# A change to a kernel

A Trainium2 kernel in Tile. Each change is traced through the code before it is run; then its result is given, and at the end why.

## The inputs

From the reference program:

~~~python
D_MODEL = 1024
BATCH = 1
SEQ = 256
DEPTH = 1
CHUNK = 64
D_CONV = D_MODEL
CONV_WIDTH = 31
D_SGU = D_MODEL
SGU_BLOCK = 128
SGU_GROUPS = 8
SGU_GROUP_DIM = D_SGU // SGU_GROUPS
D_IN = 2 * D_CONV + 2 * D_SGU + 2 * D_MODEL
SPLITS = (D_CONV, 2 * D_CONV, 2 * D_CONV + 2 * D_SGU, 2 * D_CONV + 2 * D_SGU + D_MODEL)
N_EXPERTS = 32
TOP_K = 4
D_EXPERT = D_MODEL
SWIGLU_LIMIT = 7.0
SWIGLU_ALPHA = 1.702
MOE_BLOCK = 128
LN_EPS = 1e-5
DEEPNORM_ALPHA = float((2 * DEPTH) ** 0.25)
DEEPNORM_BETA = float((8 * DEPTH) ** -0.25)
RET_WIDTH = D_MODEL
RET_HEADS = 8
RET_HEAD_DIM = RET_WIDTH // RET_HEADS
RET_CHUNK = 128
ROPE_BASE = 10000.0
LRU_WIDTH = D_MODEL
LRU_BLOCKS = 8
LRU_BLOCK_DIM = LRU_WIDTH // LRU_BLOCKS
LRU_C = 8.0
CONV_WIDTH_2 = 4
MIX_WIDTH = RET_WIDTH + LRU_WIDTH
IN_SPLITS = (RET_WIDTH, 2 * RET_WIDTH, 3 * RET_WIDTH, 4 * RET_WIDTH, 4 * RET_WIDTH + LRU_WIDTH)
IN_WIDTH = 4 * RET_WIDTH + 2 * LRU_WIDTH
NORM_EPS = 1e-6
DEPTH_3 = 2
N_MIXERS = 2
def setup_inputs(seed=0):
    out = dict(first_inputs(seed))
    for name, value in second_inputs(seed + 1).items():
        if name != "x":
            out[name + "_2"] = value
    for name, value in third_inputs(seed + 2).items():
        if name != "x":
            out[name + "_3"] = value
    return out
def setup_inputs(seed=0):
    import zlib
    import numpy as np
    out = dict(_drawn_inputs(seed))
    spreads = {}
    factors = {'b_in': 6.262,
     'conv_b': 8.0,
     'ln_a_g': 7.749,
     'ln_a_b': 8.0,
     'b_a': 8.0,
     'ln_v_g': 8.0,
     'ln_v_b': 8.0,
     'b_s': 4.489,
     'b_b': 8.0,
     'b_out': 3.607,
     'b_router': 7.708,
     'b_gu': 5.667,
     'b_dn': 8.0,
     'conv_b_2': 2.85,
     'gate_a_b_2': 33.825,
     'gate_x_b_2': 8.0,
     'gla_norm_3': 5.39,
     'gla_head_gain_3': 37.019,
     's5_norm_3': 48.888,
     's5_lam_re_3': 64.0,
     's5_lam_im_3': 32.232,
     's5_log_dt_3': 32.832,
     's5_b_re_3': 45.808,
     's5_b_im_3': 45.088,
     's5_c_re_3': 44.368,
     's5_c_im_3': 45.592,
     's5_b_glu_3': 59.282,
     'final_norm_3': 30.79}
    for name, (base, spread) in spreads.items():
        noise = np.random.default_rng([zlib.crc32(name.encode()), seed]).standard_normal(out[name].shape)
        drawn = base * np.exp(spread * noise) if base else spread * noise
        out[name] = __import__('jax').numpy.asarray(drawn.astype(out[name].dtype))
    for name, factor in factors.items():
        out[name] = (out[name] * factor).astype(out[name].dtype)
    return out
~~~

## The kernel

This version passes the check below. Parts that the changes do not touch are left out, as marked.

~~~python
import math
from contextlib import ExitStack
import numpy as np
import concourse.bass as bass
import concourse.tile as tile
from concourse import mybir
from concourse.masks import make_identity
F32 = mybir.dt.float32
F32R = mybir.dt.float32r
I32 = mybir.dt.int32
U32 = mybir.dt.uint32
AF = mybir.ActivationFunctionType
# ... lines 13 to 16 left out
P = 128
T = 256
D = 1024
NE = 32
ALPHA = float(2 ** 0.25)
LN_EPS = 1e-5
# ... lines 23 to 38 left out
for _n, _c in (("c", 8), ("b_in", 48), ("conv_w", 31 * 8), ("conv_b", 8), ("ln_a_g", 8), ("ln_a_b", 8),
               ("b_a", 8), ("b_b", 8), ("norm_in_g", 8), ("conv_w_2", 32), ("conv_b_2", 8),
# ... lines 41 to 43 left out
ROWS = ("b_v", "ln_v_g", "ln_v_b", "b_out", "post1_g", "post1_b", "post2_g", "post2_b",
# ... lines 45 to 47 left out
class Stream:
    def __init__(self, K, ctx, name, plan, nw, nh, side, wp=None):
        self.K, self.plan, self.nw, self.ahead = K, plan, nw, nh - 1
        self.wp = wp or ctx.enter_context(K.tc.tile_pool(name=f"wp_{name}", bufs=nw, side=side, reuse_waits="tile"))
        self.hl = ctx.enter_context(K.tc.tile_pool(name=f"hl_{name}", bufs=nh, side=side, reuse_waits="tile"))
# ... lines 53 to 56 left out
    def load(self):
        K, plan = self.K, self.plan
        while len(self.tiles) < len(plan) and len(self.tiles) < self.used + self.nw:
# ... lines 60 to 62 left out
            for rows, src in srcs:
# ... lines 64 to 69 left out
                K.nc.sync.dma_start(o, src)
# ... lines 71 to 80 left out
    def split(self, into=None):
        K, nc = self.K, self.K.nc
# ... lines 83 to 94 left out
        if into is None:
            hi = self.hl.tile([P, 2, 512], F32R, tag="wh", name="wh")
            lo = self.hl.tile([P, 2, 512], F32R, tag="wl", name="wl")
# ... lines 98 to 100 left out
        K.lo_engine().tensor_sub(lo, w[:, k0:k0 + 2], hi.bitcast(F32))
# ... lines 102 to 114 left out
class Kern:
    def __init__(self, tc, I, out):
        self.tc, self.nc, self.I, self.out = tc, tc.nc, I, out
# ... lines 118 to 121 left out
    def tick(self):
        for item in list(self.bg):
            gen, n = item
            for _ in range(n):
# ... lines 126 to 130 left out
    def finish(self, item):
        if item in self.bg:
            self.bg.remove(item)
            for _ in item[0]:
# ... lines 135 to 139 left out
    def setup(self, ctx):
        tc, nc, I = self.tc, self.nc, self.I
        self.cst = ctx.enter_context(tc.tile_pool(name="cst", bufs=1))
        self.sm = ctx.enter_context(tc.tile_pool(name="sm", bufs=2))
# ... lines 144 to 148 left out
        self.ident = self.cst.tile([P, P], F32, name="ident")
        make_identity(nc, self.ident)
# ... lines 151 to 155 left out
        nc.gpsimd.memset(self.epsln, LN_EPS)
    def V(self, name, i=None):
        o, n = PV[name]
        if i is None:
            return self.pv[:, o:o + n]
        return self.pv[:, o + i:o + i + 1]
# ... lines 162 to 172 left out
    def dense_tok(self, xs, nk, evac):
        nc = self.nc
        ps = [self.pd.tile([P, 512], F32, tag="pd", name="pt") for _ in range(2)]
# ... lines 176 to 190 left out
        ps = self.tr_banks()
        self.tr_part(ps, xs, 0, nk, nk)
        self.tr_evac(ps, evac, pair)
    def tr_banks(self):
        return [self.pd.tile([P, 2, T], F32, tag="pd", name="pt") for _ in range(2)]
# ... lines 196 to 210 left out
    def tr_evac(self, ps, evac, pair=False):
# ... lines 212 to 217 left out
    def rstd(self, var, eps, scale=None, n=1, r=None):
        nc = self.nc
        if r is None:
            v = self.sm.tile([P, n], F32, tag=f"rv{n}", name="rv")
        else:
            v = r
        if scale is None:
            nc.vector.tensor_scalar(v, var, eps, None, op0=ALU.add)
        else:
            nc.vector.tensor_scalar(v, var, scale, eps, op0=ALU.mult, op1=ALU.add)
        if r is None:
            r = self.sm.tile([P, n], F32, tag=f"rs{n}", name="rs")
        nc.gpsimd.tensor_tensor(r, v, self.half[:, :n], op=ALU.pow)
        return r
    def ln_rows(self, src, dst, eps=LN_EPS):
        nc = self.nc
        st = self.sm.tile([P, 2, 6], F32, tag="bst", name="bst")
        for h in range(2):
            nc.vector.bn_stats(st[:, h], src[:, h * 512:(h + 1) * 512])
        mv = self.sm.tile([P, 2], F32, tag="bmv", name="bmv")
        nc.vector.bn_aggr(mv, st.rearrange("p a b -> p (a b)"))
        r = self.rstd(mv[:, 1:2], eps)
        nc.vector.tensor_scalar(dst, src, mv[:, 0:1], r, op0=ALU.subtract, op1=ALU.mult)
    def square(self, src, scr, half, t):
        with self.tc.high_priority(offset=400):
            return self.nc.scalar.activation(scr, src, AF.Square, scale=D ** -0.5, accum_out=self.ss[:, half, t:t + 1])
    def mean_squares(self):
        self.ss = self.sm.tile([P, 2, 2], F32, tag="ss", name="ss")
        return self.ss
    def root(self, v, name):
        r = self.sm.tile([P, 2], F32, tag=name, name=name)
        with self.tc.high_priority(offset=400):
            self.last_root = self.nc.gpsimd.tensor_tensor(r, v, self.half[:, :2], op=ALU.pow)
        return r
    def rms_r(self, ss):
        v = self.sm.tile([P, 2], F32, tag="msv", name="msv")
        with self.tc.high_priority(offset=400):
            self.nc.vector.scalar_tensor_tensor(v, ss[:, 0], EPS, ss[:, 1], op0=ALU.add, op1=ALU.add)
        return v
    def diagonal(self, r):
# ... lines 258 to 264 stand in the diff
            bufs = {None: self.nb4, "a8": self.n8}.get(tag)
        t = (pool or self.ap).tile([P, n], F32, tag=tag or "b4", name=name, bufs=bufs)
        (eng or self.nc.scalar).dma_start(t, bass.AP(tensor=src_row.tensor, offset=src_row.offset, ap=[[0, P], [1, n]]))
        return t
    def rowb(self, name, **kw):
        i = ROWS.index(name)
        return self.bcast(self.I["rows"][i], name=name, **kw)
    def to_T(self, xn, xh, xl, g=None, diag=None):
        nc = self.nc
        for k in range(0, 8, 2):
            ps = self.px.tile([P, 2, T], F32, tag="px", name="tp")
            for q in range(2):
                for t in range(2):
                    o, i_ = ps[:, q, t * P:(t + 1) * P], xn[:, t, (k + q) * P:(k + q + 1) * P]
                    if diag is None:
                        nc.tensor.transpose(o, i_, self.ident)
                    else:
                        nc.tensor.matmul(o, i_, diag[:, t], start=True, stop=True)
            for q in range(2):
                kk = k + q
                oh, ol = xh[:, kk], xl[:, kk]
                gg = g(kk) if g is not None else 1.0
                nc.scalar.activation(oh, ps[:, q], AF.Copy, scale=gg)
                if g is None:
                    nc.vector.tensor_sub(ol, ps[:, q], oh.bitcast(F32))
                else:
                    nc.vector.scalar_tensor_tensor(ol, ps[:, q], gg, oh.bitcast(F32), op0=ALU.mult, op1=ALU.subtract)
    def block1(self, ctx):
        nc, I = self.nc, self.I
# ... lines 294 to 335 left out
        def mod_T(row):
            pt = self.px.tile([P, 4, P], F32, tag="px", name="pmt")
            for q in range(4):
                nc.tensor.transpose(pt[:, q], row[:, q * P:(q + 1) * P], self.ident)
# ... lines 340 to 344 left out
        for k in range(0, 8, 2):
            ps = self.px.tile([P, 2, T], F32, tag="px", name="tp")
            for q in range(2):
                for t in range(2):
                    nc.tensor.transpose(ps[:, q, t * P:(t + 1) * P], xn[:, t, (k + q) * P:(k + q + 1) * P], self.ident)
# ... lines 350 to 357 left out
        hh = self.a8("hh", F32R)
        hl = self.a8("hl", F32R)
        for k in range(8):
            sc, sh = modT[:, 8 + k:9 + k], modT[:, k:k + 1]
            v = self.ap.tile([P, T], F32, tag="tv", name="tv")
            nc.scalar.activation(hh[:, k], xnT[:, k], AF.Identity, scale=sc, bias=sh)
            nc.vector.tensor_scalar(v, xnT[:, k], sc, sh, op0=ALU.mult, op1=ALU.add)
            (nc.gpsimd if k % 2 else nc.vector).tensor_sub(hl[:, k], v, hh[:, k].bitcast(F32))
        hs = [(hh, hl, 0)]
# ... lines 367 to 378 left out
        for n in range(2):
            def ev_val(m, ps, n=n):
                c = 4 * n + m
                nc.scalar.activation(yap[:, c, 30:], ps, AF.Identity, bias=self.V("b_in", c))
            def ev_gate(m, ps, n=n):
                c = 4 * n + m
                s = self.ap.tile([P, T], F32, tag="tv", name="sg")
                nc.scalar.activation(s, ps, AF.Sigmoid, bias=self.V("b_in", 8 + c))
                nc.vector.tensor_mul(yap[:, c, 30:], yap[:, c, 30:], s)
            self.dense_tr(hs, 8, ev_val)
            self.dense_tr(hs, 8, ev_gate)
# ... lines 390 to 396 left out
        for n in range(2):
# ... lines 398 to 401 left out
            self.dense_tok(hs, 8, ev_v)
# ... lines 403 to 407 left out
        for n in range(2):
            def ev_u(m, ps, n=n):
                c = 4 * n + m
                nc.scalar.activation(u[:, c], ps, AF.Gelu, bias=self.V("b_in", 16 + c))
            self.dense_tr(hs, 8, ev_u)
# ... lines 413 to 434 left out
        for (dst, base) in ((ga, 32), (gb, 40)):
            for n in range(2):
                def ev_g(m, ps, n=n, dst=dst, base=base):
                    c = 4 * n + m
                    nc.scalar.activation(dst[:, c], ps, AF.Sigmoid, bias=self.V("b_in", base + c))
                self.dense_tr(hs, 8, ev_g)
# ... lines 441 to 445 left out
        def conv_norm():
# ... lines 447 to 450 left out
            nc.scalar.activation(mean, pm, AF.Copy, scale=1.0 / D)
            sq = self.a8("sq")
            for k in range(0, 8, 4):
                nc.vector.tensor_sub(conv[:, k:k + 4], conv[:, k:k + 4], mean[:, None, :].to_broadcast([P, 4, T]))
                nc.scalar.activation(sq[:, k:k + 4], conv[:, k:k + 4], AF.Square)
            yield
            pvv = self.px.tile([P, T], F32, tag="px", name="pvar")
            for k in range(8):
                nc.tensor.matmul(pvv, self.ones, sq[:, k], start=k == 0, stop=k == 7)
            r = self.rsqrt_wide(pvv, 1.0 / D, self.epsln)
            yield
            for k in range(0, 8, 2):
                nc.vector.tensor_mul(conv[:, k:k + 2], conv[:, k:k + 2], r[:, None, :].to_broadcast([P, 2, T]))
                for kk in (k, k + 1):
                    t1 = self.ap.tile([P, T], F32, tag="tv", name="ya")
                    nc.scalar.activation(t1, conv[:, kk], AF.Silu, scale=self.V("ln_a_g", kk), bias=self.V("ln_a_b", kk))
# ... lines 467 to 498 left out
        p1g, p1b = p1[:, 0], p1[:, 1]
        rr = self.a8("rr", shape=(P, 2, D))
        rrT = self.a8("rrT")
        st = [self.sm.tile([P, 2, 6], F32, tag="bst", name="bst") for _ in range(2)]
        def ev_o(t, ps, n):
            s = slice(n * 512, (n + 1) * 512)
            nc.vector.tensor_mul(rr[:, t, s], ps, g1b[:, s])
            nc.vector.tensor_add(rr[:, t, s], rr[:, t, s], xb[:, t, s])
            nc.vector.bn_stats(st[t][:, n], rr[:, t, s])
        def turn(t, n):
            ps = self.px.tile([P, 4, P], F32, tag="px", name="tp")
            for q in range(4):
                nc.tensor.transpose(ps[:, q], rr[:, t, (4 * n + q) * P:(4 * n + q + 1) * P], self.ident)
# ... lines 512 to 523 left out
        hl = self.ws.parts
        for t in range(2):
            ps = self.pd.tile([P, 512], F32, tag="pd", name="pt")
            for k in range(8):
                hi, lo = hl[k // 2]
# ... lines 529 to 537 left out
            self.first_norms(t, rr, st[t], p1g, p1b)
# ... lines 539 to 542 left out
    def route_setup(self):
        nc, I, rt = self.nc, self.I, self.rt
# ... lines 545 to 547 left out
        br = rt.tile([1, NE], F32, name="br")
        nc.sync.dma_start(br, I["b_router"])
        self.w1 = rt.tile([P, 8, NE], F32, name="w1")
# ... lines 551 to 562 left out
        self.rc = rt.tile([P, 4, NE], F32, name="rc")
        nc.vector.tensor_copy(self.rc, pc)
        iot = self.iot = rt.tile([P, P], F32, name="iot")
        nc.gpsimd.iota(iot, pattern=[[1, P]], base=0, channel_multiplier=0, allow_small_or_imprecise_dtypes=True)
        icol = self.icol = rt.tile([P, 1], F32, name="icol")
        nc.gpsimd.iota(icol, pattern=[[0, 1]], base=0, channel_multiplier=1, allow_small_or_imprecise_dtypes=True)
        self.tri = rt.tile([P, P], F32, name="tri")
        nc.vector.tensor_scalar(self.tri, iot, icol, None, op0=ALU.is_gt)
        self.id4 = rt.tile([P, NE], F32, name="id4")
        nc.vector.tensor_reduce(self.id4, self.ident.rearrange("p (j e) -> p e j", j=4), axis=AX.X, op=ALU.add)
        keyb = self.keyb = rt.tile([NE, NE + 1], F32, name="keyb")
        nc.gpsimd.tensor_scalar(keyb[:, 0:NE], iot[:NE, :NE], -1.0, None, op0=ALU.mult)
        nc.gpsimd.tensor_scalar(keyb[:, NE:], icol[:NE], -1.0, None, op0=ALU.mult)
        nc.gpsimd.memset(keyb[:, 0:1], 65536.0)
        nc.gpsimd.memset(keyb[0:1, NE:], 65536.0)
        self.capr = rt.tile([1, NE], F32, name="capr")
        for r0, r1, cp in CLASSES:
            nc.gpsimd.memset(self.capr[:, r0:r1], float(cp))
        self.s1, self.s2 = {}, {}
    def first_norms(self, t, rr, st, p1g, p1b):
        nc, x, rt = self.nc, self.xres, self.rt
        mv = rt.tile([P, 2], F32, name=f"mv1{t}")
# ... lines 585 to 602 stand in the diff
        self.s2[t] = mv, self.rstd(mv[:, 1:2], LN_EPS, r=rt.tile([P, 1], F32, name=f"r2{t}"))
    def logits(self, rrT):
        nc, rt = self.nc, self.rt
        pl = self.px.tile([P, 2, P], F32, tag="px", name="pl")
        for t in range(2):
            for h in range(2):
                for j in range(4):
                    k = 4 * h + j
                    nc.tensor.matmul(pl[32 * j:32 * j + 32, t], self.w1[:, k], rrT[:, k, t * P:(t + 1) * P],
                                     start=h == 0, stop=h == 1)
        part = self.ap.tile([P, 2, P], F32, tag="tv", name="part")
        lg = self.lg = rt.tile([P, 2, NE], F32, name="lg")
# ... lines 615 to 618 left out
        with self.tc.issue_after(self.last_stats.ins):
            for t in range(2):
                (m1, r1), (m2, r2) = self.s1[t], self.s2[t]
                o = lg[:, t]
                co = rt.tile([P, 2], F32, name=f"co{t}")
# ... lines 624 to 631 left out
    def ln_pair(self, src, st, dst=None):
        nc = self.nc
        dst = src if dst is None else dst
        mv = self.sm.tile([P, 2, 2], F32, tag="bmv2", name="bmv2")
        for t in range(2):
            nc.vector.bn_aggr(mv[:, t], st[t].rearrange("p a b -> p (a b)"))
        r = self.rstd(mv[:, :, 1], LN_EPS, n=2)
        nm = self.sm.tile([P, 1], F32, tag="nmr", name="nmr")
        nc.vector.scalar_tensor_tensor(nm, mv[:, 1, 0:1], -1.0, r[:, 1:2], op0=ALU.mult, op1=ALU.mult)
        nc.scalar.activation(dst[:, 1], src[:, 1], AF.Identity, scale=r[:, 1:2], bias=nm)
        nc.vector.tensor_scalar(dst[:, 0], src[:, 0], mv[:, 0, 0:1], r[:, 0:1], op0=ALU.subtract, op1=ALU.mult)
    def moe(self, ctx):
        tc, nc, I = self.tc, self.nc, self.I
        mp = ctx.enter_context(tc.tile_pool(name="moe", bufs=1, side="right", reuse_waits="tile"))
# ... lines 646 to 648 left out
        x1 = self.xres
# ... lines 650 to 666 left out
        for t in range(2):
            mv, r = self.s2[t]
            if t:
                nb = self.sm.tile([P, 1], F32, tag="nmr", name="nmr")
                nc.vector.scalar_tensor_tensor(nb, mv[:, 0:1], -1.0, r, op0=ALU.mult, op1=ALU.mult)
                nc.scalar.activation(h2[:, t], x1[:, t], AF.Identity, scale=r, bias=nb)
            else:
                nc.vector.tensor_scalar(h2[:, t], x1[:, t], mv[:, 0:1], r, op0=ALU.subtract, op1=ALU.mult)
        def transposed(t):
            o = m2.tile([P, 8, P], F32, tag="xg", name="h2T")
            for k0 in range(0, 8, 4):
                ps = self.px.tile([P, 4, P], F32, tag="px", name="tp")
                for q in range(4):
                    nc.tensor.transpose(ps[:, q], h2[:, t, (k0 + q) * P:(k0 + q + 1) * P], self.ident)
# ... lines 681 to 683 left out
        def modulate(o, i, k):
            if k % 2:
                nc.vector.tensor_scalar(o, i, sc2(k), sh2(k), op0=ALU.mult, op1=ALU.add)
            else:
                nc.scalar.activation(o, i, AF.Identity, scale=sc2(k), bias=sh2(k))
# ... lines 689 to 704 left out
        A = mp.tile([P, 2, NE], F32, name="A")
# ... lines 706 to 730 left out
        def scatter(pos, ws, J):
# ... lines 732 to 737 left out
            for t in range(2):
                nc.tensor.transpose(pt[:, t], cw[:, t], self.ident)
# ... lines 740 to 767 left out
        with tc.issue_after(got_ids.ins):
            nc.vector.tensor_scalar(nm, mx[:, :, 0], -1.0, None, op0=ALU.mult)
            for t in range(2):
                nc.scalar.activation(ex[:, t], mx[:, t, 0:4], AF.Exp, bias=nm[:, t:t + 1], accum_out=sme[:, t:t + 1])
# ... lines 772 to 784 left out
        for i in range(2):
            for t in range(2):
                nc.tensor.transpose(pt[:, i, t], PW[:, i, t], self.ident)
        nc.scalar.activation(PWT, pt, AF.Copy)
        ps = self.px.tile([P, 2, 2, NE], F32, tag="px", name="paws")
# ... lines 790 to 803 left out
        def gate_up(r, J, xg, tg, ahead=None):
            M, Wd = P // J, E1 // J
            npt = max(1, 4 // J)
            ps = [self.pd.tile([P, 512], F32, tag="pd", name="pgu") for _ in range(npt)]
# ... lines 808 to 829 left out
        def swiglu(J, pairs):
# ... lines 831 to 833 left out
            for i, (pg, pu) in enumerate(pairs):
# ... lines 835 to 838 left out
                nc.scalar.activation(sg, g, AF.Sigmoid, scale=1.702)
# ... lines 840 to 844 left out
        def down_product(J, act, td):
# ... lines 846 to 848 left out
            for h0 in range(0, nh, 4):
                n = min(4, nh - h0)
                pt = self.px.tile([P, n, P], F32, tag="px", name="pat")
                for h in range(n):
                    nc.tensor.transpose(pt[:, h], act[:, (h0 + h) * P:(h0 + h + 1) * P], self.ident)
                nc.scalar.activation(aT[:, h0:h0 + n], pt, AF.Copy)
            po = [self.px.tile([P, 512], F32, tag="px", name="po") for _ in range(2)]
# ... lines 856 to 862 left out
        def down(r, J, act, td, cT, gain=None):
            po = down_product(J, act, td)
            ob = m2.tile([P, 2, 512], F32, tag="act", name="ob", bufs=3)
            for n in range(2):
                if gain is None:
                    nc.scalar.activation(ob[:, n], po[n], AF.Copy)
                else:
                    nc.vector.tensor_mul(ob[:, n], po[n], gain[:, n * 512:(n + 1) * 512])
            for n in range(2):
                for t in range(2):
                    pc = self.px.tile([P, 512], F32, tag="px", name="pcmb")
                    nc.tensor.matmul(pc, cT[:, t], ob[:, n], start=True, stop=True)
                    yo = y[:, t, n * 512:(n + 1) * 512]
                    if r == 0:
# ... lines 877 to 885 stand in the diff
            if r == 0:
                tg, dn = tg0, dn0
            else:
                e = nc.sync.value_load(ids[0:1, r:r + 1], min_val=0, max_val=NE - 1)
                tg, dn = weights(lambda a: a[bass.ds(e, 1)].rearrange("a b p k n -> (a b) p k n" if len(a.shape) == 5
                                                                     else "a b p n -> (a b) p n"))
            if i:
                xg, cT = gq
# ... lines 894 to 904 left out
            if i == NE - 2:
                rows = [o for _ in range(2) for o in
# ... lines 907 to 912 left out
                g2b, p2g, p2b, bdn = rows
                bias_down(bdn[:NE])
                for t in range(2):
                    nc.gpsimd.tensor_mul(y[:, t], y[:, t], g2b)
                    nc.vector.scalar_tensor_tensor(y[:, t], x1[:, t], ALPHA, y[:, t], op0=ALU.mult, op1=ALU.add)
        over = nc.values_load(self.ovi[0:1, 0:1], min_val=0, max_val=NE)
        with tc.If(over > 0):
# ... lines 920 to 926 left out
            for t in range(2):
                nc.tensor.transpose(pt[:, t], ov[:, t], self.ident)
            nc.tensor.transpose(pt[:, 2, 0:NE], R, self.ident[:NE, :NE])
# ... lines 930 to 954 left out
            with tc.For_i(0, over, 1) as j:
                eid = self.sm.tile([1, 1], I32, tag="eid", name="eid")
# ... lines 957 to 959 left out
                wcol = self.sm.tile([P, 2], F32, tag="wcol", name="wcol")
# ... lines 961 to 968 left out
                for t in range(2):
                    hT = transposed(t)
                    ps = [self.pd.tile([P, 512], F32, tag="pd", name="pgu") for _ in range(4)]
# ... lines 972 to 974 left out
                        for i in range(4):
                            nc.tensor.matmul(ps[i], hT[:, k], tg[k][:, 0, i * 512:(i + 1) * 512],
                                             start=False, stop=k == 7)
                    act = swiglu(1, [(ps[0], ps[2]), (ps[1], ps[3])])
                    po = down_product(1, act, td)
                    for n in range(2):
                        yo = y[:, t, n * 512:(n + 1) * 512]
                        ob = m2.tile([P, 512], F32, tag="g", name="ob")
# ... lines 983 to 1000 stand in the diff
        (lo_eng or nc.vector).tensor_sub(ol, src, oh.bitcast(F32))
    def plan_block2(self):
        a, b = self.I["w_in_2"], self.I["w_out_2"]
        return dense(a, 0, 1, 6, 7, 2, 3, 4, 5, 10, 11, 8, 9) + dense(b, (0, 1), (0, 0), (1, 1), (1, 0))
    def plan_gla(self):
        c, d = self.I["gla_w_in"], self.I["gla_w_out"]
        return [("r", self.I["gla_w_r"])] + dense(c, 2, 3, 4, 5, 0, 1, 6, 7, 8, 9) \
            + dense(d, (0, 0), (0, 1), (1, 0), (1, 1))
    def block2(self, ctx):
        tc, nc, I = self.tc, self.nc, self.I
# ... lines 1011 to 1020 stand in the diff
        nc.scalar.activation(ab, lam, AF.Abs)
        nc.scalar.activation(e, ab, AF.Exp, scale=-1.0)
        nc.vector.tensor_scalar(s, e, 2.0, None, op0=ALU.add)
        nc.vector.reciprocal(s, s)
        nc.vector.tensor_mul(s, s, e)
        nc.vector.tensor_mul(s2, s, s)
        nc.vector.tensor_scalar(p_, s2, 1.0 / 17, None, op0=ALU.mult)
        for c in (15, 13, 11, 9, 7, 5, 3):
# ... lines 1029 to 1041 left out
        hs = [(hh, hl, 0)]
        if self.s5_pool is not None:
# ... lines 1044 to 1048 left out
        for n in range(2):
# ... lines 1050 to 1057 left out
            self.dense_tr(hs, 8, ev_x)
# ... lines 1059 to 1062 left out
        def recurrence():
            for n in range(8):
# ... lines 1065 to 1067 left out
                nc.scalar.activation(rg[:, n], ps[:, 0], AF.Sigmoid, bias=self.V("gate_a_b", n))
                sig = nc.scalar.activation(ig[:, n], ps[:, 1], AF.Sigmoid, bias=self.V("gate_x_b", n))
                nc.gpsimd.tensor_mul(ig[:, n], ig[:, n], xc[:, n])
                yield
            for n in range(8):
                with tc.issue_after(sig.ins):
                    nc.scalar.activation(a[:, n], rg[:, n], AF.Exp, scale=nsp[:, n:n + 1])
                    nc.scalar.activation(a2[:, n], rg[:, n], AF.Exp, scale=nsp2[:, n:n + 1])
                    nc.scalar.activation(rg[:, n], rg[:, n], AF.Tanh, scale=psp[:, n:n + 1])
# ... lines 1077 to 1087 left out
        for n in range(2):
            def ev_v(t, ps, n=n):
                nc.scalar.activation(v[:, t, n * 512:(n + 1) * 512], ps, AF.Copy)
            self.dense_tok(hs, 8, ev_v)
        qk = []
        for nm in ("qT", "kT"):
            dst = self.a8(nm, shape=(P, 4, 2, T))
            for n in range(2):
# ... lines 1096 to 1103 left out
                self.dense_tr(hs, 8, ev_q, pair=True)
# ... lines 1105 to 1107 left out
        def retention():
            po = None
            for h in range(8):
# ... lines 1111 to 1119 left out
                st = ap.tile([P, 384], F32, tag="st", name="st", bufs=3)
                nc.vector.tensor_mul(st[:, 0:256], ps[:, 0:256], dec)
                nc.vector.tensor_mul(st[:, 256:384], ps[:, 256:384], dec[:, 0:P])
                if h % 4 == 0:
                    po = [self.px.tile([P, 4, P], F32, tag="px", name="po") for _ in range(2)]
                vh = slice(h * P, (h + 1) * P)
                nc.tensor.matmul(po[0][:, h % 4], st[:, 0:P], v[:, 0, vh], start=True, stop=True)
                nc.tensor.matmul(po[1][:, h % 4], st[:, P:T], v[:, 0, vh], start=True, stop=False)
                nc.tensor.matmul(po[1][:, h % 4], st[:, 256:384], v[:, 1, vh], start=False, stop=True)
                if h % 4 == 3:
                    for t in range(2):
                        mv = self.sm.tile([P, 4, 2], F32, tag="gmv", name="gmv")
                        for i in range(4):
                            bs = self.sm.tile([P, 6], F32, tag="gbs", name="gbs")
                            nc.vector.bn_stats(bs, po[t][:, i])
                            nc.vector.bn_aggr(mv[:, i], bs)
                        r = self.rstd(mv[:, :, 1], EPS, n=4)
                        for i in range(4):
                            hh_ = h - 3 + i
                            nc.vector.tensor_scalar(v[:, t, hh_ * P:(hh_ + 1) * P], po[t][:, i], mv[:, i, 0:1],
                                                    r[:, i:i + 1], op0=ALU.subtract, op1=ALU.mult)
# ... lines 1141 to 1143 left out
        for n in range(2):
# ... lines 1145 to 1150 left out
            self.dense_tr(hs, 8, ev_gl)
        self.finish(ret)
        for n in range(2):
            def ev_gr(t, ps, n=n):
                s_ = slice(n * 512, (n + 1) * 512)
                t1 = ap.tile([P, 512], F32, tag="rot", name="sgr")
                nc.scalar.activation(t1, ps, AF.Silu)
                nc.vector.tensor_mul(v[:, t, s_], v[:, t, s_], t1)
            self.dense_tok(hs, 8, ev_gr)
        yrh, yrl = self.a8("yrh", F32R), self.a8("yrl", F32R)
        self.to_T(v, yrh, yrl)
        sn, scr = self.a8("sn", shape=(P, 2, D)), self.a8("scr", shape=(P, 2, D))
        ng = self.bcast(I["rows"][ROWS.index("norm_out_g")], tag="a8", eng=nc.sync)
        s1 = self.mean_squares()
        s2 = self.mean_squares()
        for n in range(2):
# ... lines 1167 to 1177 stand in the diff
        with tc.high_priority(offset=400):
            nc.vector.scalar_tensor_tensor(v, v1, EPS, s2[:, 0], op0=ALU.mult, op1=ALU.add)
            nc.vector.tensor_add(v, v, s2[:, 1])
        self.diagonal(self.root(v, "msr3"))
        with tc.issue_after(self.last_root.ins):
            self.r1 = self.root(v1, "msr")
    def gla(self, ctx):
        tc, nc, I = self.tc, self.nc, self.I
        x = self.xres
# ... lines 1187 to 1193 stand in the diff
        self.to_T(x, hh, hl, g=lambda k: self.V("gla_norm", k), diag=self.diag)
        hs = [(hh, hl, 0)]
        scr = self.dr.tile([T, D], F32, name="xscr")
        for t in range(2):
            nc.gpsimd.tensor_scalar(x[:, t], x[:, t], self.r1[:, t:t + 1], None, op0=ALU.mult)
            nc.scalar.dma_start(scr[t * P:(t + 1) * P], x[:, t])
        for t in range(2):
            src = bass.AP(tensor=scr.tensor, offset=scr.offset + 4 * t * D, ap=[[D, 4], [8 * D, 32], [1, D]])
            nc.sync.dma_start(x[:, t], src)
        pr = self.px.tile([P, T], F32, tag="px", name="pr")
        for k in range(8):
            nc.tensor.matmul(pr, wrs[:, 0, k], hh[:, k], start=k == 0, stop=False)
            nc.tensor.matmul(pr, wrs[:, 0, k], hl[:, k], start=False, stop=False)
            nc.tensor.matmul(pr, wrs[:, 1, k], hh[:, k], start=False, stop=k == 7)
# ... lines 1208 to 1220 left out
        def gate_chain():
            for h in range(4):
                pg = self.px.tile([P, T], F32, tag="px", name="pgt")
                nc.tensor.matmul(pg, wg[:, h * P:(h + 1) * P], rT, start=True, stop=True)
                nc.scalar.activation(ab[:, h], pg, AF.Abs, bias=self.V("b_gate", h))
                nc.vector.tensor_scalar(mn[:, h], pg, self.V("b_gate", h), 0.0, op0=ALU.add, op1=ALU.min)
                yield
            nc.scalar.activation(ab, ab, AF.Exp, scale=-1.0)
            nc.scalar.activation(ab, ab, AF.Ln, bias=1.0)
# ... lines 1230 to 1236 left out
            last = bc3[:, :, 63:64]
            IT = 1.0 / 16.0
            nc.vector.tensor_sub(en.rearrange("p h (n s) -> p (h n) s", s=64), last.to_broadcast([P, 16, 64]), bc3)
            nc.scalar.activation(dl, bc3[:, :, 63], AF.Exp, scale=IT)
            yield
            nc.scalar.activation(ep, bc, AF.Exp, scale=IT)
            yield
            nc.scalar.activation(em, bc, AF.Exp, scale=-IT)
            nc.scalar.activation(en, en, AF.Exp, scale=IT)
# ... lines 1246 to 1254 left out
        for n in range(4):
            def ev_v(t, ps, n=n):
                nc.scalar.activation(v[t][:, n * 512:(n + 1) * 512], ps, AF.Copy)
            self.dense_tok(hs, 8, ev_v)
        self.finish(gates)
        self.dense_tr(hs, 8, ev_q)
        self.dense_tr(hs, 8, ev_k)
# ... lines 1262 to 1265 left out
        for t in range(2):
# ... lines 1267 to 1273 left out
            for h in range(4):
                nc.tensor.transpose(pk[:, h], ke[:, h, ts], self.ident)
            nc.scalar.activation(keT[:, t], pk, AF.Copy)
        def head(h):
            hv = slice(h * 512, (h + 1) * 512)
            S = None
            for t in range(2):
                Sn = []
                for half in range(2):
# ... lines 1283 to 1290 left out
                    if So is None:
# ... lines 1292 to 1297 left out
                for half in range(2):
                    if Sn[half] is not None:
# ... lines 1300 to 1302 left out
                sq = ap.tile([P, 512], F32, tag="rot", name="sq")
                ss = self.sm.tile([P, 1], F32, tag="rss", name="rss")
                nc.scalar.activation(sq, po, AF.Square, accum_out=ss)
                r = self.rstd(ss, EPS, scale=1.0 / 512)
                nc.vector.tensor_scalar(v[t][:, hv], po, r, None, op0=ALU.mult)
                yield
        for n in range(4):
            def ev_z(t, ps, n=n):
                s_ = slice(n * 512, (n + 1) * 512)
                nc.scalar.activation(z[t][:, s_], ps, AF.Silu)
                nc.vector.tensor_mul(z[t][:, s_], z[t][:, s_], v[t][:, s_])
            chain = self.background(head(n), 2)
            self.dense_tok(hs, 8, lambda t, ps: None if self.finish(chain) else ev_z(t, ps))
        ys = []
        for hf in range(2):
            yh, yl = self.a8(f"yh{hf}", F32R), self.a8(f"yl{hf}", F32R)
            self.to_T2(z, hf * D, yh, yl, g=lambda k, hf=hf: self.V("head_gain", 8 * hf + k))
            ys.append((yh, yl, 0))
        sq = self.a8("sq", shape=(P, 2, D))
        self.mean_squares()
# ... lines 1323 to 1330 stand in the diff
        nc = self.nc
        for k in range(0, 8, 2):
            ps = self.px.tile([P, 2, T], F32, tag="px", name="tp")
            for q in range(2):
                for t in range(2):
                    c0 = off + (k + q) * P
                    nc.tensor.transpose(ps[:, q, t * P:(t + 1) * P], z[t][:, c0:c0 + P], self.ident)
            for q in range(2):
                kk = k + q
# ... lines 1340 to 1342 left out
                nc.scalar.activation(oh, pi, AF.Copy, scale=g(kk))
                nc.vector.scalar_tensor_tensor(ol, pi, g(kk), oh.bitcast(F32), op0=ALU.mult, op1=ALU.subtract)
    def s5_setup(self):
        tc, nc, I = self.tc, self.nc, self.I
        pp = self.s5_pool
        V, G = nc.vector, nc.gpsimd
# ... lines 1349 to 1384 left out
        nc.scalar.activation(s2_, r, AF.Sin, scale=0.5)
# ... lines 1386 to 1421 left out
    def s5_steps(self):
        tc, nc, I = self.tc, self.nc, self.I
        pp = self.s5_pool
        V, G = nc.vector, nc.gpsimd
# ... lines 1426 to 1428 left out
        def step(i):
# ... lines 1430 to 1437 left out
            for o, (a0, a1, op) in enumerate((((br, cr), (bi, ci), ALU.subtract), ((bi, cr), (br, ci), ALU.add))):
# ... lines 1439 to 1446 left out
            def expand(dst, x0, x1, m0, neg):
# ... lines 1448 to 1450 left out
                for c, (c0, c1, op) in enumerate(((0, 1, ALU.subtract), (2, 0, ALU.subtract) if neg else (1, 0, ALU.add))):
                    o = dst[:, :, c].rearrange("p r (j i) -> p r j i", i=16)
                    G.tensor_tensor(t_, xb(x1), pb(c1), op=ALU.mult)
# ... lines 1454 to 1464 left out
        def products(i, bl, cm):
            q, b = divmod(i, 4)
            bo = pt_([P, 4, 2, 2, 64], "bo")
            with tc.issue_after(self.mm.ins):
                for r0 in range(0, 4, 2):
                    pt = self.px.tile([P, 2, 2, P], F32, tag="px", name="pbl")
                    for k in range(4):
                        nc.tensor.transpose(pt[:, k // 2, k % 2], bl[:, r0 + k // 2, k % 2], self.ident)
# ... lines 1473 to 1479 left out
            with tc.issue_after(self.mm.ins):
# ... lines 1481 to 1490 left out
        for i in range(16):
            for n_, _ in enumerate(step(i)):
# ... lines 1493 to 1497 left out
    def plan_s5(self):
        I = self.I
# ... lines 1500 to 1502 left out
        wg, wo = I["s5_w_glu"], I["s5_w_out"]
        g = lambda k: [("d", wg[n, k // 2][:, 4 * (k % 2):4 * (k % 2) + 4]) for n in range(2)]
        return (u(0) + u(1) + u(2) + u(3) + bd(0) + bd(1) + bd(2) + bd(3) + z(0) + z(1) + z(2) + cd(0) + z(3)
                + cd(1) + g(0) + cd(2) + g(1) + cd(3) + g(2) + g(3) + dense(wg, (2, 0), (2, 1), (3, 0), (3, 1))
                + dense(wo, *((n, h) for n in range(2) for h in range(2))))
    def s5(self, ctx):
        tc, nc, I = self.tc, self.nc, self.I
        x = self.xres
# ... lines 1511 to 1517 stand in the diff
        self.to_T(x, hh, hl, g=lambda k: self.V("s5_norm", k), diag=self.diag)
        hs = [(hh, hl, 0)]
        vv = b16("vv", shape=(P, 32, 8, 16))
        for q in range(4):
            def ev_u(t, ps, q=q):
                for jl in range(4):
                    jr = 7 - (4 * t + jl)
# ... lines 1525 to 1531 stand in the diff
            self.dense_tok(hs, 8, ev_u)
        U = b16("U", shape=(P, 32, P))
        for g0 in range(0, 32, 4):
            pt = self.px.tile([P, 4, P], F32, tag="px", name="pu")
            for i in range(4):
                nc.tensor.transpose(pt[:, i], vv[:, g0 + i].rearrange("p j i -> p (j i)"), self.ident)
            if g0 % 8:
                nc.vector.tensor_copy(U[:, g0:g0 + 4], pt)
            else:
# ... lines 1541 to 1559 left out
        for m0 in range(0, 16, 2):
            pt = self.px.tile([P, 4, 4, 32], F32, tag="px", name="pzt")
            for i in range(4):
                nc.tensor.transpose(pt[:, i].rearrange("p q n -> p (q n)"), zr[:, m0 + i // 2, i % 2], self.ident)
# ... lines 1564 to 1572 left out
        def chunks():
            for n in range(1, 31):
                ta = self.sm.tile([P, P], F32, tag="ta", name="ta")
                tb = self.sm.tile([P, 16, 2, 4], F32, tag="tb", name="tb")
# ... lines 1577 to 1593 left out
        def gate(n):
            def ev_z(m, ps):
                nc.scalar.activation(zs[:, 4 * n + m], ps, AF.Silu)
            self.dense_tr(hs, 8, ev_z)
# ... lines 1598 to 1605 left out
        def outputs(b):
# ... lines 1607 to 1621 left out
            for j0 in range(0, 8, 4):
                pt = self.px.tile([P, 4, P], F32, tag="px", name="pyt")
                for j in range(4):
                    nc.tensor.transpose(pt[:, j], Y[:, j0 + j].rearrange("p g i -> p (g i)"), self.ident)
                dst = yT[:, :, 32 * j0:32 * j0 + P].rearrange("p q (j n) -> p j q n", n=32)
                nc.scalar.activation(dst, pt.rearrange("p j (q n) -> p j q n", n=32), AF.Gelu_apprx_tanh)
            s_ = slice(4 * b, 4 * b + 4)
            nc.scalar.activation(yh[:, s_], yT, AF.Copy)
            nc.vector.tensor_sub(yl[:, s_], yT, yh[:, s_].bitcast(F32))
# ... lines 1631 to 1644 left out
        for b in range(3):
            for _ in outputs(b + 1):
# ... lines 1647 to 1650 left out
        for n in range(4):
            def ev_g(m, ps, n=n):
                c = 4 * n + m
                t1 = ap.tile([P, T], F32, tag="tv", name="sg", bufs=3)
                nc.scalar.activation(t1, ps, AF.Sigmoid, bias=self.V("b_glu", c))
# ... lines 1656 to 1660 left out
                self.dense_tr(ys, 16, ev_g)
        fg = b16("fg", shape=(P, D))
        self.nc.sync.dma_start(fg, bass.AP(tensor=I["rows"].tensor, offset=I["rows"][ROWS.index("final_norm")].offset,
                                           ap=[[0, P], [1, D]]))
        sq = b16("sq", shape=(P, 2, D))
        self.mean_squares()
        for n in range(2):
            def ev_o(t, ps, n=n):
# ... lines 1669 to 1675 stand in the diff
            if t:
                nc.scalar.activation(sq[:, t], x[:, t], AF.Copy, scale=r[:, t:t + 1])
            else:
                nc.vector.tensor_scalar(sq[:, t], x[:, t], r[:, t:t + 1], None, op0=ALU.mult)
            dst = bass.AP(tensor=self.out.tensor, offset=self.out.offset + 4 * t * D, ap=[[D, 4], [8 * D, 32], [1, D]])
            nc.sync.dma_start(dst, sq[:, t])
    def rsqrt_wide(self, ps, scale, eps_tile):
        nc = self.nc
        v = self.ap.tile([P, T], F32, tag="tv", name="rw_v")
        nc.vector.tensor_scalar(v, ps, scale, LN_EPS, op0=ALU.mult, op1=ALU.add)
# ... lines 1686 to 1694 left out
def tile512(w):
    K, N = w.shape
    a = w.reshape(K // 1024, 8, P, N // 512, 512).transpose(3, 0, 2, 1, 4)
    return np.ascontiguousarray(a if K > 1024 else a[:, 0])
def layout(i):
# ... lines 1700 to 1702 left out
    parts = dict(c=col(f["c"][0]), b_in=col(f["b_in"][0]), conv_w=col(f["conv_w"][0].reshape(-1)),
                 conv_b=col(f["conv_b"][0]), ln_a_g=col(f["ln_a_g"][0]), ln_a_b=col(f["ln_a_b"][0]),
                 b_a=col(f["b_a"][0]), b_b=col(f["b_b"][0]), norm_in_g=col(f["norm_in_g_2"]),
# ... lines 1706 to 1749 left out
    s_, c_ = np.arange(P)[:, None], np.arange(P)[None, :]
    z["gla_mask"] = ((s_ <= c_) & (s_ // 64 == c_ // 64)).astype(np.int32)
# ... lines 1752 to 1768 left out
def build(tc, I, out):
    with ExitStack() as ctx:
        K = Kern(tc, I, out)
        K.setup(ctx)
        with ExitStack() as c2:
            K.wp = c2.enter_context(tc.tile_pool(name="wp", bufs=9, side="left", reuse_waits="tile"))
            K.rt = c2.enter_context(tc.tile_pool(name="rt", bufs=1, side="left"))
            with ExitStack() as c3:
# ... lines 1777 to 1784 stand in the diff
            with ExitStack() as c3:
                K.act_pool(c3, "block2", 8, 0, "right")
                K.block2(c3)
            with ExitStack() as c3:
                K.act_pool(c3, "gla", 6, 1, "right")
                K.gla(c3)
            K.finish(K.s5_bg)
        with ExitStack() as c2:
            K.stream(c2, "s5", K.plan_s5(), 9, 3, "left")
            K.act_pool(c2, "s5", 0, 0, "right")
            K.s5(c2)
def kernel(**inputs):
# ... lines 1797 to 1800 left out
    I = {n[3:]: nc.dram_tensor(n, a.shape, mybir.dt.from_np(a.dtype), kind="ExternalInput").ap()
# ... lines 1802 to 1807 left out
~~~

## The check

Each version is built for the chip and then run in the instruction-level simulator with its race detector on. The run must end, and the outputs must be finite and agree with the reference within bounds. A version can fail by a data race, a semaphore race, a deadlock, NaN or inf, wrong values, a read of memory that it has not written, or a refusal by the build. The simulator fills memory that was never written with NaN and refuses most reads of bytes that still belong to an earlier tile. Tile gives a tile its slot at its first write; tiles of one tag take their slots in the order in which the code first writes them, while other ready work may be reordered; a deadlock over slots is found when the kernel is built.

## Change 1, to the kernel above

~~~diff
--- before.py
+++ after.py
@@ -258,7 +258,8 @@
         self.diag = self.dg.tile([P, 2, P], F32, tag="diag", name="diag")
         for t in range(2):
             with self.tc.high_priority(offset=400):
-                self.nc.vector.tensor_scalar(self.diag[:, t], self.ident, r[:, t:t + 1], None, op0=ALU.mult)
+                self.last_diag = self.nc.vector.tensor_scalar(self.diag[:, t], self.ident, r[:, t:t + 1], None,
+                                                              op0=ALU.mult)
         return self.diag
     def bcast(self, src_row, n=D, name="bc", tag=None, pool=None, eng=None, bufs=None):
         if pool is None:
@@ -585,18 +586,14 @@
         nc.vector.bn_aggr(mv, st.rearrange("p a b -> p (a b)"))
         r = self.rstd(mv[:, 1:2], LN_EPS, r=rt.tile([P, 1], F32, name=f"r1{t}"))
         self.s1[t] = mv, r
-        if t == 0:
-            nb = rt.tile([P, 1], F32, name="nb1")
-            nc.vector.scalar_tensor_tensor(nb, mv[:, 0:1], -1.0, r, op0=ALU.mult, op1=ALU.mult)
-            nc.scalar.activation(x[:, t], rr[:, t], AF.Identity, scale=r, bias=nb)
-        else:
-            nc.vector.tensor_scalar(x[:, t], rr[:, t], mv[:, 0:1], r, op0=ALU.subtract, op1=ALU.mult)
         s2 = self.sm.tile([P, 2, 6], F32, tag="bst2", name="bst2")
         hs = [slice(0, 512), slice(512, D)]
         for h in range(2):
-            nc.vector.tensor_mul(x[:, t, hs[h]], x[:, t, hs[h]], p1g[:, hs[h]])
-            (nc.vector if t and h else nc.gpsimd).tensor_add(x[:, t, hs[h]], x[:, t, hs[h]], p1b[:, hs[h]])
-        for h in (1, 0) if t else (0, 1):
+            nc.vector.scalar_tensor_tensor(x[:, t, hs[h]], rr[:, t, hs[h]], mv[:, 0:1], p1g[:, hs[h]],
+                                           op0=ALU.subtract, op1=ALU.mult)
+        for h in range(2):
+            nc.vector.scalar_tensor_tensor(x[:, t, hs[h]], x[:, t, hs[h]], r, p1b[:, hs[h]], op0=ALU.mult, op1=ALU.add)
+        for h in range(2):
             nc.vector.bn_stats(s2[:, h], x[:, t, hs[h]])
         mv = rt.tile([P, 2], F32, name=f"mv2{t}")
         self.last_stats = nc.vector.bn_aggr(mv, s2.rearrange("p a b -> p (a b)"))
@@ -877,9 +874,14 @@
                         nc.scalar.activation(yo, pc, AF.Copy)
                     else:
                         nc.vector.tensor_add(yo, yo, pc)
+                    if gain is not None:
+                        stats(t, n)
         def inputs(r):
             p_, w_ = pos[:, :, r:r + 1], WS[:, :, r:r + 1]
             return gather(p_, cls(r)), scatter(p_, w_, cls(r))
+        st = [self.sm.tile([P, 2, 6], F32, tag="bst", name="bst") for _ in range(2)]
+        def stats(t, h):
+            nc.vector.bn_stats(st[t][:, h], y[:, t, h * 512:(h + 1) * 512])
         cT = gq = None
         for i, r in enumerate(ORDER):
             J = cls(r)
@@ -983,18 +985,24 @@
                         nc.vector.scalar_tensor_tensor(ob, po[n], wcol[:, t:t + 1], g2b[:, n * 512:(n + 1) * 512],
                                                        op0=ALU.mult, op1=ALU.mult)
                         nc.vector.tensor_add(yo, yo, ob)
-        st = [self.sm.tile([P, 2, 6], F32, tag="bst", name="bst") for _ in range(2)]
+            for t in range(2):
+                for h in range(2):
+                    stats(t, h)
+        mv = self.sm.tile([P, 2, 2], F32, tag="bmv2", name="bmv2")
+        for t in range(2):
+            nc.vector.bn_aggr(mv[:, t], st[t].rearrange("p a b -> p (a b)"))
+        r = self.rstd(mv[:, :, 1], LN_EPS, n=2)
         hs = [slice(0, 512), slice(512, D)]
-        for h in range(2):
-            for t in range(2):
-                nc.vector.bn_stats(st[t][:, h], y[:, t, hs[h]])
-        self.ln_pair(y, st)
+        for t in range(2):
+            for h in range(2):
+                (nc.gpsimd if t and not h else nc.vector).scalar_tensor_tensor(
+                    y[:, t, hs[h]], y[:, t, hs[h]], mv[:, t, 0:1], p2g[:, hs[h]], op0=ALU.subtract, op1=ALU.mult)
         self.mean_squares()
-        for t in range(2):
-            for h in range(2):
-                nc.vector.tensor_mul(y[:, t, hs[h]], y[:, t, hs[h]], p2g[:, hs[h]])
-                a = (nc.vector if h else nc.gpsimd).tensor_add(x1[:, t, hs[h]], y[:, t, hs[h]], p2b[:, hs[h]])
-                self.last = a, self.square(x1[:, t, hs[h]], y[:, t, hs[h]], h, t)
+        for t, h in ((0, 0), (0, 1), (1, 1), (1, 0)):
+            nc.vector.scalar_tensor_tensor(x1[:, t, hs[h]], y[:, t, hs[h]], r[:, t:t + 1], p2b[:, hs[h]],
+                                           op0=ALU.mult, op1=ALU.add)
+            self.last = self.square(x1[:, t, hs[h]], y[:, t, hs[h]], h, t)
+        return self.root(self.rms_r(self.ss), "msr")
     def split_T(self, src, oh, ol, lo_eng=None):
         nc = self.nc
         nc.scalar.activation(oh, src, AF.Copy)
@@ -1011,10 +1019,10 @@
         x = self.xres
         ap = self.ap
         self.lo_cycle = [nc.vector]
-        with tc.issue_after(self.last[0].ins), tc.issue_after(self.last[1].ins):
+        with tc.issue_after(self.last_diag.ins), tc.issue_after(self.last.ins):
             self.ws.prime()
         hh, hl = self.a8("hh", F32R), self.a8("hl", F32R)
-        self.to_T(x, hh, hl, g=lambda k: self.V("norm_in_g", k), diag=self.diagonal(self.root(self.rms_r(self.ss), "msr")))
+        self.to_T(x, hh, hl, g=lambda k: self.V("norm_in_g", k), diag=self.diag)
         sp = ap.tile([P, 8, 8], F32, tag="sp", name="sp", bufs=1)
         lam = self.V("lru_lambda")
         ab, e, s, s2, p_, nsp = (sp[:, i] for i in range(6))
@@ -1167,11 +1175,11 @@
             def ev_o(t, ps, n=n):
                 s_ = slice(n * 512, (n + 1) * 512)
                 nc.vector.tensor_add(sn[:, t, s_], ps, x[:, t, s_])
-                mul = nc.vector.tensor_mul(x[:, t, s_], sn[:, t, s_], ng[:, s_])
+                nc.vector.tensor_mul(x[:, t, s_], sn[:, t, s_], ng[:, s_])
                 for ss, src in ((s1, sn), (s2, x)):
                     self.ss = ss
                     last = self.square(src[:, t, s_], scr[:, t, s_], n, t)
-                self.last = mul, last
+                self.last = last
             self.dense_tok([(ylh, yll, 0), (yrh, yrl, 0)], 16, ev_o)
         v1 = self.rms_r(s1)
         v = self.sm.tile([P, 2], F32, tag="msv3", name="msv3")
@@ -1187,7 +1195,7 @@
         ap = self.ap
         wr = self.ws.raws(1)[0][:, 0:8 * P].rearrange("p (a b) -> p a b", b=P)
         wrs = self.a8("wrs", F32R, shape=(P, 2, 8, P))
-        with tc.issue_after(self.last[0].ins), tc.issue_after(self.last[1].ins):
+        with tc.issue_after(self.last_diag.ins), tc.issue_after(self.last.ins):
             self.split_T(wr, wrs[:, 0], wrs[:, 1])
             self.ws.prime()
         hh, hl = self.a8("hh", F32R), self.a8("hl", F32R)
@@ -1323,8 +1331,8 @@
         for n in range(2):
             def ev_o(t, ps, n=n):
                 s_ = slice(n * 512, (n + 1) * 512)
-                add = nc.vector.tensor_add(x[:, t, s_], ps, x[:, t, s_])
-                self.last = add, self.square(x[:, t, s_], sq[:, t, s_], n, t)
+                nc.vector.tensor_add(x[:, t, s_], ps, x[:, t, s_])
+                self.last = self.square(x[:, t, s_], sq[:, t, s_], n, t)
             self.dense_tok(ys, 16, ev_o)
         self.diagonal(self.root(self.rms_r(self.ss), "msr"))
     def to_T2(self, z, off, xh, xl, g):
@@ -1511,7 +1519,7 @@
         ap = self.ap
         ws = self.ws
         b16 = lambda name, dt=F32, shape=(P, 16, T): ap.tile(list(shape), dt, tag="a16", name=name, bufs=5)
-        with tc.issue_after(self.last[0].ins), tc.issue_after(self.last[1].ins):
+        with tc.issue_after(self.last_diag.ins), tc.issue_after(self.last.ins):
             ws.prime()
         hx = b16("hx", F32R, shape=(P, 2, 8, T))
         hh, hl = hx[:, 0], hx[:, 1]
@@ -1525,7 +1533,7 @@
                     o = vv[32 * q:32 * q + 32, :, jr]
                     i_ = ps[32 * jl:32 * jl + 32].rearrange("p (g i) -> p g i", i=16)
                     with tc.high_priority(offset=400):
-                        if t:
+                        if t and jl < 3:
                             nc.vector.tensor_copy(o, i_)
                         else:
                             nc.scalar.activation(o, i_, AF.Copy)
@@ -1669,7 +1677,7 @@
                 s_ = slice(n * 512, (n + 1) * 512)
                 nc.vector.tensor_add(x[:, t, s_], ps, x[:, t, s_])
                 self.square(x[:, t, s_], sq[:, t, s_], n, t)
-                (nc.gpsimd if t else nc.vector).tensor_mul(x[:, t, s_], x[:, t, s_], fg[:, s_])
+                nc.vector.tensor_mul(x[:, t, s_], x[:, t, s_], fg[:, s_])
             self.dense_tok([(y3h, y3l, 0), (y3h, y3l, 8)], 16, ev_o)
         r = self.root(self.rms_r(self.ss), "msr")
         for t in range(2):
@@ -1777,8 +1785,9 @@
                 K.act_pool(c3, "block1", 8, 3, "right")
                 K.block1(c3)
             with ExitStack() as c3:
-                K.moe(c3)
+                r = K.moe(c3)
         K.dg = ctx.enter_context(tc.tile_pool(name="dg", bufs=1, side="left"))
+        K.diagonal(r)
         with ExitStack() as c2:
             K.stream(c2, "block2", K.plan_block2() + K.plan_gla(), 4, 3, "left")
             K.s5_pool = c2.enter_context(tc.tile_pool(name="s5p", bufs=1, side="left", reuse_waits="tile"))
~~~

### Trace

1. The hunks, in order.
 - `diagonal`: keeps its last `tensor_scalar` as `last_diag`.
 - `first_norms`: drops `nb1`, the normalising activation or `tensor_scalar`, the `tensor_mul` and the split adds. Two vector `scalar_tensor_tensor` per half replace them, on `x`, `rr`, `mv`, `r`, `p1g`, `p1b`.
 - `down`: calls `stats(t, n)` when `gain` is set. `st` (sm, tag "bst") moves up.
 - MoE tail: `stats` repeats inside the `If`, `ln_pair` is inlined, affine steps are fused (one on gpsimd), and `root` is returned.
 - block2, gla, s5: `self.last` becomes one instruction, and the guards become `last_diag` and `last`.
 - s5 `ev_u`: the copy with `t = 1, jl = 3` goes to scalar.
 - s5 `ev_o`: the `fg` multiply is always on vector.
 - `build`: `K.diagonal(r)` after `K.dg` is made.

2. `first_norms` values. The first pass writes `x = (rr - mv[:,0:1]) * p1g`, the second `x = x * r + p1b`. Expanded, this is (rr - mean)·g·r + b, the old result for both t. Shapes for h=0: `x[:, t, 0:512]` and `rr[:, t, 0:512]` are [P,512], and `p1g[:, 0:512]` is [P,512]. The scalars `mv[:,0:1]` and `r` are [P,1] F32. Is `mv` still the first statistic? It is rebound to `mv2{t}` only after the last affine use, and `self.s1[t] = mv, r` stores the first tile earlier. Both tensor inputs cover all partitions from 0, so no quadrant mismatch arises.

3. Ordering in that block. `r` comes from gpsimd `pow`, and the vector reads it only in the second pass. The first pass does not need it. The Trainium skill's VectorE page warns that a same-engine read-after-write with no semaphore can be stale; here pass one writes `x`, pass two reads it, and `bn_stats` reads that result. These are tile accesses, from which Tile generates its waits. The removed gpsimd adds and the scalar activation leave no reader of `nb1` in the printed lines. Closed.

4. `st` before its use. `down` is defined above `st` and `stats`, but a Python closure looks names up when called, and the calls come in the later `for i, r in enumerate(ORDER)`. Which calls carry `gain` is in the left-out lines. The printed ones multiply `y` by `g2b` and add `ALPHA * x1` at `i == NE - 2`; gain then fits the product after that. For such a call the trips are (n,t) = (0,0), (0,1), (1,0), (1,1). Each trip does its `tensor_add(yo, yo, pc)`, then `bn_stats(st[t][:, n], y[:, t, n*512:...])`. All four entries of st are written, each from its finished half.

5. Slots for "bst". sm has `bufs=2`. Block1 takes two tiles with that tag in `ev_o`, last read by `bn_aggr` in `first_norms`. The two in `moe` first get written at (0,0) and (0,1), so st[0] precedes st[1], both after block1's readers. No third "bst" tile has a printed first write between those writes and the aggregation. No waiting cycle.

6. The overflow branch. If `over > 0`, `yo` gains further terms inside `For_i`. Would the statistics then be old? After the loop, still inside `tc.If` by indentation, `stats(t, h)` runs for all four pairs and overwrites st. If not taken, the step 4 values stand and `y` is unchanged. `bn_aggr` therefore sees current numbers on both paths, and st is initialised on both.

7. MoE tail values. `bn_aggr` fills `mv[:, t]`; `rstd(mv[:, :, 1], LN_EPS, n=2)` gives [P,2]. Then y = (y - mean_t)·p2g, followed by x1 = y·r_t + p2b, equal to the old normalise, gain and add. The second order (0,0), (0,1), (1,1), (1,0) covers each pair once. The pair done on gpsimd, (1,0), is consumed last. `square` reads the finished `x1` half and uses the same `y` half as scratch; that write follows the vector's read of `y`, a hazard that Tile tracks. `mean_squares()` allocates ss before the squares, and they fill all four cells before `rms_r` reads them.

8. Is the new gpsimd operand form legal? `y`, `mv`, `p2g` are F32 in SBUF, no PSUM is touched, and the scalar is a [P,1] pointer. The rule that GpSimd cannot reach PSUM, as the Trainium skill's PSUM page states, is kept. The kernel already runs `tensor_scalar` with a pointer scalar and `tensor_tensor` there; whether `scalar_tensor_tensor` is accepted on this engine the Trainium skill does not say. This stays a small residual build risk.

9. The returned `r`. `root` allocates from `self.sm`, entered on the outer `ctx`, so closing c3 and c2 does not free it. `K.dg` exists before `K.diagonal(r)`, whose tile "diag" is the first in that pool. `to_T` in block2 reads `self.diag`, which printed `diagonal` sets. Values match the former inline call.

10. The guards. Does `last_diag` exist before each use? block2: set in `build`. gla: block2 calls `self.diagonal(self.root(v, "msr3"))` before its last `root`. s5: gla ends with `self.diagonal(...)`. `self.last` is a scalar `activation` each time, returned by `square`. Could an edge close a cycle? The guarded `prime` and `split_T` are traced after the diagonal; the diagonal needs `root`, `ident` and the previous diag's readers, none of which depends on the priming. With `bufs=1`, block2's second diag waits for the first `to_T`'s matmuls, already traced. No cycle.

11. s5 `ev_u`. For t=1, jl=0..2 go to vector, jl=3 to scalar; jr = 7 - (4+jl) runs 3, 2, 1, 0, so the writes into `vv` are disjoint. The reads of `ps` are PSUM partitions 0–95 by vector and 96–127 by scalar, one bank. The PSUM page puts the collision at bank and quadrant, and these quadrants differ. Tile also orders same-bank pairs within a tensor. Both engines allow the F32 read.

12. s5 `ev_o`. The add writes x, `square` reads it on scalar, then the vector multiply overwrites x with x·fg. The overwrite waits on the square through the tile dependency, as it did for t=0. Final scaling by r is unchanged.

13. Weighing. No value, slot or ordering fault follows from the printed lines. The riskiest new access is the statistics taken early in `down`, closed by `stats(t, h)` repeated inside the `If` after the loop. What remains is the unprinted gain call and acceptance of the gpsimd `scalar_tensor_tensor`. The forecast is that the check should pass.

Verdict before the run: it passes the check (chance of passing: 86 in 100).

### Result

The version was refused by the build.

~~~text
ValueError: I-8499: Engine Pool is invalid for TensorScalarPtr instruction. Must be DVE. A scalar_tensor_tensor runs only on the Vector engine (DVE), and the compiler refuses the program. Use nc.vector.scalar_tensor_tensor
  line 1814, in kernel: build(tc, I, out)
  line 1788, in build: r = K.moe(c3)
  line 998, in moe: (nc.gpsimd if t and not h else nc.vector).scalar_tensor_tensor(
~~~

## Trying a fix

The message refuses a TensorScalarPtr instruction on the Pool engine: `scalar_tensor_tensor` runs only on the Vector engine. It names line 998 in `moe`, reached from line 1788 in `build`. Change 1 wrote that line as `(nc.gpsimd if t and not h else nc.vector).scalar_tensor_tensor(`. The loop visits t = 0, 1 and h = 0, 1, so the third of its four calls, t = 1 with h = 0, picks `nc.gpsimd` and ends the build. Step 8 left exactly this acceptance open as a build risk. A repair has to issue that call on vector. Splitting it into two gpsimd operations would keep the engine but lose the fused step the change set out to make; the vector form keeps operands and rounding order alike for all four halves. No other printed line calls `scalar_tensor_tensor` through gpsimd.

~~~diff
--- before.py
+++ after.py
@@ -996,5 +996,5 @@
         for t in range(2):
             for h in range(2):
-                (nc.gpsimd if t and not h else nc.vector).scalar_tensor_tensor(
+                nc.vector.scalar_tensor_tensor(
                     y[:, t, hs[h]], y[:, t, hs[h]], mv[:, t, 0:1], p2g[:, hs[h]], op0=ALU.subtract, op1=ALU.mult)
         self.mean_squares()
~~~

All four calls in the loop now use the engine that the message asks for, with the form already used in `first_norms`, so the refusal should go. The values are those of step 7, and no tile, slot or byte is added. Tile derives the waits from the same accesses. The remaining risk is a fault that the early refusal hid, in the unprinted calls with `gain`, the statistics around the `If`, or the new `last_diag` guards; none is visible in the printed code. Chance of passing: 88 in 100.

The patched version passed the check.

The run confirms that the build accepts all four calls on vector and that the check finds nothing behind the refusal; the patched version was not run on a chip. The patch cures the fault for the check. It gives up only the gpsimd share of this loop, one call of four, and keeps the fused form. The printed code shows no other place to mend. The early statistics and the new guards passed with the rest, but no run tested them alone.

## Why change 1 failed

The deciding rule is the message's: a `scalar_tensor_tensor` belongs to the Vector engine alone, whatever its operands. Before the change nothing here broke that rule: the one `scalar_tensor_tensor` of `ln_pair`, which makes `nm`, was on vector, `ln_pair` normalised `y` with a vector `tensor_scalar` and a scalar `activation`, the gain was a vector `tensor_mul`, and the switch to gpsimd stood before a plain `tensor_add`.

On a chip. The build refuses this version, so no program exists and nothing reaches a chip.

The trace in hindsight. Step 8 found the place and asked the right question, then left it open as a "small residual build risk". It leaned on the kernel running `tensor_scalar` with a pointer scalar and `tensor_tensor` on gpsimd, as if acceptance of those carried over to a different operation. The printed code gave a warning: every other printed `scalar_tensor_tensor`, as in `rms_r`, `to_T` and `ln_pair`, is called on `nc.vector`, while the elementwise work given to gpsimd uses `tensor_sub`, `tensor_mul`, `tensor_add`, `tensor_tensor` or `tensor_scalar`. The removed lines did the same: only `tensor_add`, and `tensor_mul` in the `ev_o` of s5, carried a switch to gpsimd. That pattern is a warning, not proof. Step 13 then ranked the early statistics above this call.

Step 5 speaks only of printed first writes, so its slot argument also rests on lines left out: `ln_rows` takes a tile with `tag="bst"` too, and its callers are not shown. The patched version keeps the early `st` and passed, so no slot fault followed.

To carry over. When a change fuses operations and leaves an engine switch in front of the new call, check that each engine the switch can choose accepts that exact operation. Pool taking `tensor_scalar` and `tensor_tensor` does not show that it takes `scalar_tensor_tensor`.
